# A change to a kernel

A Trainium2 kernel in raw Bass. Each change is traced through the code before it is run; then its result is given, and at the end why.

## The inputs

From the reference program:

~~~python
D_MODEL = 2048
BATCH = 1
SEQ = 256
DEPTH = 2
HEAD_DIM = 128
EPS = 1e-6
DN_QK_HEADS = 8
DN_V_HEADS = 16
DN_DK = 128
DN_DV = 128
DN_CONV = 4
DN_CHUNK = 64
SW_HEADS = 8
SW_PATTERNS = ((128, 1), (512, 4), (2048, 16))
SW_GROUPS = 3
SW_BLOCK = 128
ROPE_THETA = 500000.0
ROPE_DIM = HEAD_DIM // 4
SC_WIDTH = 3072
SC_CONV = 3
A_Q = DN_QK_HEADS * DN_DK
A_K = DN_QK_HEADS * DN_DK
A_V = DN_V_HEADS * DN_DV
A_Z = A_V
B_Q = SW_GROUPS * SW_HEADS * HEAD_DIM
B_K = SW_HEADS * HEAD_DIM
B_V = SW_HEADS * HEAD_DIM
B_Z = B_V
HYB_IN = A_Q + A_K + A_V + A_Z + 2 * DN_V_HEADS + B_Q + B_K + B_V + B_Z
HYB_MIX = A_V + B_V
N_EVEN = (DEPTH + 1) // 2
N_ODD = DEPTH // 2
DEPTH_2 = 1
SSM_WIDTH = D_MODEL // 2
SSM_GROUP = 16
SSM_GROUPS = SSM_WIDTH // SSM_GROUP
SSM_STATE = 64
DT_MIN = 0.001
DT_MAX = 0.1
ATTN_HEADS = 8
ATTN_WIDTH = ATTN_HEADS * HEAD_DIM
MOBA_BLOCK = 256
MOBA_TOPK = 3
Q_BLOCK = 128
REL_BUCKETS = 32
REL_MAX_DIST = 128
D_FF = 4 * D_MODEL
N_MOD = 6
NEG_INF = -1e30
def setup_inputs(seed=0):
    out = dict(first_inputs(seed))
    for name, value in second_inputs(seed + 1).items():
        if name != "x":
            out[name + "_2"] = value
    return out
def setup_inputs(seed=0):
    import zlib
    import numpy as np
    out = dict(_drawn_inputs(seed))
    spreads = {}
    factors = {'rel_bias_2': 3.609,
     'norm_mix_g_2': 8.0,
     'ssm_a_re_2': 64.0,
     'ssm_a_im_2': 64.0,
     'ssm_log_dt_2': 64.0,
     'ssm_b_re_2': 64.0,
     'ssm_b_im_2': 64.0,
     'ssm_c_re_2': 64.0,
     'ssm_c_im_2': 64.0,
     'w_glu_2': 2.712,
     'b_glu_2': 61.92,
     'norm_mlp_g_2': 6.132,
     'norm_final_g_2': 7.811}
    for name, (base, spread) in spreads.items():
        noise = np.random.default_rng([zlib.crc32(name.encode()), seed]).standard_normal(out[name].shape)
        drawn = base * np.exp(spread * noise) if base else spread * noise
        out[name] = __import__('jax').numpy.asarray(drawn.astype(out[name].dtype))
    for name, factor in factors.items():
        out[name] = (out[name] * factor).astype(out[name].dtype)
    return out
~~~

## The kernel

This version passes the check below. Parts that the changes do not touch are left out, as marked.

~~~python
import math
import numpy as np
import concourse.bass as bass
from concourse import mybir
P = 128
T = 256
D = 2048
KC = D // P
EPS = 1e-6
NEG = -1e30
F32 = mybir.dt.float32
F32R = mybir.dt.float32r
# ... lines 13 to 16 left out
V_HEADS = 16
# ... lines 18 to 26 left out
SLAB_N = 4
SLAB = SLAB_K * SLAB_N * P
# ... lines 29 to 34 stand in the diff
N_HYB = QK_HEADS * HYB_GROUPS_PER_HEAD
OUT_A_K, OUT_B_K = 16, 8
# ... lines 37 to 46 left out
CONST_WIDTHS = [
    ("ident", 128), ("upper", 128), ("ones", 128),
# ... lines 49 to 55 stand in the diff
    at, out = 0, {}
    for name, w in widths:
# ... lines 58 to 68 left out
def program(nc, stack, ins, out_d):
    base0 = 16512
    top = [base0]
    named = [0]
    def place(name, shape, dt=F32):
        n = 4
        for s in shape[1:]:
            n *= s
        n = (n + 31) // 32 * 32
        t = nc.alloc_sbuf_tensor_at(name, list(shape), dt, offset=top[0])
        top[0] += n
        assert top[0] <= 229368, (name, top[0])
        return t
# ... lines 82 to 85 left out
    xs = place("xs", [P, KC, 2 * T], F32R)
# ... lines 87 to 94 left out
    rn = place("rn", [P, 8])
    mhalf = place("mhalf", [P, 8])
    dnh = place("dnh", [P, 8])
    hid_at = top[0]
# ... lines 99 to 115 left out
    ident, upper, ones = C("ident"), C("upper"), C("ones")
    top[0] = arena + 16384
# ... lines 118 to 120 left out
    top[0] = arena
    hyc = place("hyc", [P, HYC_N])
    def H(name):
        at, w = HYC[name]
        return hyc[:, at:at + w]
    cb = place("cb", [P, 4, 4 + T])
    qkv = place("qkv", [P, 4, T])
# ... lines 128 to 132 left out
    gB = place("gB", [P, 4, P])
    eg = place("eg", [P, 2, P])
# ... lines 135 to 141 stand in the diff
    Xm = place("Xm", [P, 4, 64])
    vn0 = place("vn0", [P, 2, P])
# ... lines 144 to 147 left out
    gsel = place("gsel", [P, 4])
    gcum = place("gcum", [P, V_HEADS, 2])
    gnat = place("gnat", [P, V_HEADS, 2])
    ngcum = place("ngcum", [P, V_HEADS, 2])
    beta = place("beta", [P, V_HEADS, 2])
    bhalf = place("bhalf", [P, V_HEADS, 2])
    bexp = place("bexp", [P, V_HEADS, 2])
# ... lines 155 to 161 stand in the diff
    vnat = place("vnat", [P, T])
    bzs = place("bzs", [P, T])
    bth = place("bth", [P, T])
    yb = place("yb", [P, T])
# ... lines 166 to 174 stand in the diff
    uu = place("uu", [P, 4, T])
    pc = place("pc", [P, 4, 2 + T])
    yv = place("yv", [P, 4, T])
    sth = place("sth", [P, 4, T])
    sc_end = top[0]
    top[0] = x_at - 4 * (4 * SLAB + 512)
    ada_at = top[0]
# ... lines 182 to 184 left out
    top[0] = arena2
# ... lines 186 to 203 left out
    top[0] = hid_at
# ... lines 205 to 211 left out
    top[0] = hid_at + 24 * 2 * T * 4
# ... lines 213 to 225 left out
    top[0] = second
# ... lines 227 to 229 left out
    top[0] = hid_at + 24 * 2 * T * 4
# ... lines 231 to 240 left out
    top[0] = toep_at
    ATT_BUFS = ((qvs, mSb, mPT, mvn, my, msm), (place("qvs1", [P, 2, T]), place("mSb1", [P, 384]),
                place("mPT1", [P, 384]), place("mvn1", [P, T]), place("my1", [P, T]), place("msm1", [P, 8])))
    top[0] = second
# ... lines 245 to 249 left out
    def sem(name):
        return stack.enter_context(nc.semaphore(name))
    G = [stack.enter_context(nc.psum_tensor(f"gemm{n}", [P, 512], F32)) for n in range(4)]
    ps0, ps1, ps2, ps3 = [stack.enter_context(nc.psum_tensor(f"side{n}", [P, 512], F32)) for n in range(4)]
# ... lines 254 to 265 left out
    norm_sq, norm_sum, norm_var, norm_rn, norm_bc = (sem("norm_" + n) for n in ("sq", "sum", "var", "rn", "bc"))
# ... lines 267 to 270 left out
    def S(name):
        if name not in Z:
            Z[name] = sem(name)
        return Z[name]
    def wait_lo(eng, q, slot):
        wait(eng, lo_ready[slot], q + 1)
    def walk(q0, nslabs, split, hook=None, slot0=0, pool=POOL_REST, after=None):
        for sl in range(nslabs):
            nxt = sl + AHEAD
            split(q0 + nxt // RING, nxt % RING, pool if after is None or nxt < nslabs else after)
            if hook is not None:
                hook(slot0 + 2 * sl)
                hook(slot0 + 2 * sl + 1)
    Q_OUTA = N_HYB * 2
# ... lines 285 to 301 left out
    G_MRG = G_QKV + 2
    G_WO = G_MRG + 12
# ... lines 304 to 315 stand in the diff
    ADA_2 = {2 * m: m for m in range(8)}
    ADA_3 = {3 * (m // 2) + m % 2: m for m in range(8)}
# ... lines 318 to 326 left out
    def four(ap):
        return ap.unsqueeze(1).to_broadcast([P, 4, ap.shape[1]])
    block = stack.enter_context(nc.Block())
    @block.sync
    def _(sp):
# ... lines 332 to 341 left out
        sp.dma_start(wab_at[:], ins["wab"]).then_inc(loads["hyb"], 16)
# ... lines 343 to 390 left out
    def _(pe):
        mm = nc.tensor.matmul
        def group(g, q0, nslabs, rhs, ready, hook=None, slot0=0):
            for sl in range(nslabs):
# ... lines 395 to 398 left out
                for n in range(SLAB_N):
                    if sl == 0:
                        wait(pe, bank_freed, 4 * g + n - 3)
                    for k in range(SLAB_K):
# ... lines 403 to 406 left out
                        mm(G[n][:, :], wh[:, slot, at:at + P], xk, start=first, stop=False,
                           skip_group_check=True)
                        op = mm(G[n][:, T:2 * T], wl[:, slot, at:at + P], xk[:, 0:T], start=False, stop=last,
                                skip_group_check=True)
# ... lines 411 to 423 left out
        def norm(n):
            wait(pe, norm_sq, SQ_BEFORE[n] + 4)
            for j in range(4):
                for c in range(2):
                    op = mm(ps0[:, c:c + 1], norm_bufs[n][0][:, j, c * P:(c + 1) * P], ones[:, 0:1],
                            start=(j == 0 and c == 0), stop=(j == 3), skip_group_check=True)
# ... lines 430 to 454 stand in the diff
                pe.wait_ge(S("d_sq"), it + 1)
                for a in range(2):
                    for c in range(2):
                        op = mm(ps0[:, 2 * a + c:2 * a + c + 1], sqq[:, a, c * P:(c + 1) * P], ones[:, 0:1],
                                start=True, stop=True)
                op.then_inc(S("p_norm"), 1)
# ... lines 461 to 477 stand in the diff
                pe.wait_ge(S("a_eg"), it + 1)
                for c in range(2):
                    nc.tensor.transpose(ps0[:, c * P:(c + 1) * P], qkv[:, 1, c * P:(c + 1) * P], ident)
                for j in range(4):
                    op = nc.tensor.transpose(ps1[:, j * P:(j + 1) * P],
                                             qkv[:, 2 + j // 2, (j % 2) * P:(j % 2 + 1) * P], ident)
                op.then_inc(S("p_nat"), 1)
            elif s == 4:
                pe.wait_ge(S("d_A"), it + 1)
                for j in range(4):
                    op = nc.tensor.transpose(ps2[:, j * P:(j + 1) * P], gB[:, j, :], ident)
                op.then_inc(S("p_AT"), 1)
            elif s < 23:
                lv, part = (s - 5) // 3 + 1, (s - 5) % 3
                b = 1 << lv
                if part == 0:
# ... lines 494 to 499 stand in the diff
                    op.then_inc(S("p_X"), 1)
                elif part == 1:
# ... lines 502 to 504 left out
                    for j in range(4):
                        op = mm(ps0[:, 256 + j * 64:256 + (j + 1) * 64], Em[:, j, :], Xm[:, j, :], start=True, stop=True)
# ... lines 507 to 539 left out
            elif s == 27:
                pe.wait_ge(S("a_o"), it + 1)
                for j in range(4):
                    op = mm(ps2[:, j:j + 1], sqo[:, j, :], ones[:, 0:1], start=True, stop=True)
                op.then_inc(S("p_osum"), 1)
# ... lines 545 to 576 stand in the diff
                pe.wait_ge(S("b_p"), it + 1)
                for j in range(3):
                    op = nc.tensor.transpose(ps3[:, j * P:(j + 1) * P], Pb[:, j * P:(j + 1) * P], ident)
                op.then_inc(S("bp_pt"), 1)
            elif k == 7:
                pe.wait_ge(S("b_pt"), it + 1)
                mm(ps3[:, 0:T], vnat[:, 0:P], PT[:, 0:T], start=True, stop=False, skip_group_check=True)
                mm(ps3[:, P:T], vnat[:, P:T], PT[:, T:T + P], start=False, stop=True,
                   skip_group_check=True).then_inc(S("bp_o"), 1)
        def heads(it):
            def hook(slot):
                if slot in DELTA_AT:
                    delta(DELTA_AT[slot], it)
                if slot in ATTN_AT:
                    attn(ATTN_AT[slot], it)
            return hook
# ... lines 593 to 595 left out
        for gi in range(3):
            group(gi, 2 * gi, 8, xs_of, xs_wait(0), lambda slot: gates(GATE_PE.get(slot)), 16 * gi)
# ... lines 598 to 606 left out
        for gi in range(3):
# ... lines 608 to 635 left out
        def ssm(j):
            def hook(slot):
# ... lines 638 to 664 left out
        mm(ps0[0:8, :], rel_sb[:, :], L("onehot")[0:32, :], start=True, stop=True).then_inc(S("tp_set"), 1)
# ... lines 666 to 668 left out
        for n in range(4):
            if n >= 1:
                pe.wait_ge(S("t_set"), n + 1)
            mm(ps0[:, :], L("flip"), toep[:, 2 * n:2 * n + 2, :], start=True, stop=True).then_inc(S("tp_set"), 1)
# ... lines 673 to 723 left out
    def _(act):
        A = nc.scalar.activation
        steps = [0]
        def link(op):
            steps[0] += 1
            op.then_inc(act_step, 1)
            act.wait_ge(act_step, steps[0])
# ... lines 731 to 733 left out
        def split(q, slot, _):
# ... lines 735 to 737 left out
            A(wh[:, slot, :], raw[:, slot, :], ACT.Copy).then_inc(hi_ready, 1)
        def evac(g, q_end):
            for n in range(SLAB_N):
# ... lines 741 to 745 left out
                A(tmp[:, n, :], G[n][:, T:2 * T], ACT.Copy).then_inc(tmp_ready, 1)
        def norm(n, m=None):
# ... lines 748 to 753 left out
            for q in range(4):
                act.wait_ge(norm_y, 4 * m + q + 1)
                o = xs[:, 4 * q:4 * q + 4, 0:T]
                if shift_of(n) is None:
                    A(o, y[:, :, :], ACT.Copy).then_inc(norm_hi, 1)
# ... lines 759 to 763 left out
        for slot in range(AHEAD):
            split(0, slot, POOL_ALL)
        norm(0, 0)
# ... lines 767 to 783 stand in the diff
            if slot == 26:
                act.wait_ge(S("d_conv"), h + 1)
                A(th[:, :, :], qkv[:, :, :], ACT.Tanh, scale=0.5).then_inc(S("a_tanh"), 1)
            elif slot == 30:
                act.wait_ge(S("d_silu"), h + 1)
                A(sqq[:, 0:2, :], qkv[:, 0:2, :], ACT.Square).then_inc(S("d_sq"), 1)
        def delta(s, it):
# ... lines 791 to 802 left out
            elif s == 3:
                act.wait_ge(S("p_nat"), it + 1)
                for j in range(4):
                    v, c = j // 2, j % 2
                    A(kb[:, j, :], ps0[:, c * P:(c + 1) * P], ACT.Copy, scale=bexp[:, 2 * it + v, c:c + 1])
                    A(rhsv[:, j, :], ps1[:, j * P:(j + 1) * P], ACT.Copy, scale=bhalf[:, 2 * it + v, c:c + 1])
# ... lines 809 to 814 stand in the diff
                A(Em[:, :, :], ps1[:, :], ACT.Copy).then_inc(S("a_E"), 1)
            elif s == 23:
                act.wait_ge(S("p_v0"), it + 1)
                A(vn0[:, :, :], ps2[:, 0:2 * P], ACT.Copy)
                A(wTn[:, :, :], ps2[:, 2 * P:4 * P], ACT.Copy, scale=-1.0).then_inc(S("a_v0"), 1)
            elif s == 26:
                act.wait_ge(S("p_o"), it + 1)
                A(osb[:, :, :], ps1[:, :], ACT.Copy)
                A(sqo[:, :, :], ps1[:, :], ACT.Square).then_inc(S("a_o"), 1)
            elif s == 28:
                act.wait_ge(S("ya"), it + 1)
                A(hid[:, bass.ds(2 * it, 2), 0:T], yh[:, :, :].rearrange("p j i -> p (j i)"), ACT.Copy
                  ).then_inc(S("ya_hi"), 1)
        def attn(k, it):
# ... lines 829 to 838 stand in the diff
                  accum_out=smx[:, 3:4]).then_inc(S("ba_e"), 1)
            elif k == 6:
                act.wait_ge(S("bp_pt"), it + 1)
                A(PT[:, :], ps3[:, 0:384], ACT.Copy).then_inc(S("b_pt"), 1)
            elif k == 7:
                act.wait_ge(S("yb"), it + 1)
                A(hid[:, 16 + it, 0:T], yb[:, :], ACT.Copy).then_inc(S("yb_hi"), 1)
        def heads(it):
            def hook(slot):
                if slot in DELTA_AT:
                    delta(DELTA_AT[slot], it)
                if slot in ATTN_AT:
                    attn(ATTN_AT[slot], it)
# ... lines 852 to 858 stand in the diff
            conv(slot, 0)
        def both(h):
            before = heads(h - 1)
            def hook(slot):
                before(slot)
                conv(slot, h)
            return hook
        hyb(0, first_head)
# ... lines 867 to 873 stand in the diff
                act.dma_start(x[:], ins["x"]).then_inc(loads["xback"], 16)
            evac(G_OUTA + gi, Q_OUTA + 2 * gi + 2)
        with act.Fori(0, 4) as i:
            walk(Q_OUTB + i, 4, split)
# ... lines 878 to 880 left out
        with act.Fori(0, N_SC_ITER) as j:
# ... lines 882 to 887 left out
            A(hid[:, bass.ds(4 * j, 4), 0:T], yv[:, :, :], ACT.Copy).then_inc(S("sc_hi"), 1)
# ... lines 889 to 906 left out
        def ssm(j):
            def hook(slot):
                if slot == 0:
                    A(bs[:, 0, :], bb1[:, bass.ds(j * P, P)], ACT.Copy)
                    A(bs[:, 1, :], bb2[:, bass.ds(j * P, P)], ACT.Copy).then_inc(S("m_bs"), 1)
# ... lines 912 to 918 left out
        with act.Fori(0, SSM_CHUNKS) as j:
# ... lines 920 to 926 left out
            A(hid2[:, 16 + j, 0:T], uT[:, j, :], ACT.Copy).then_inc(S("m_hi"), 1)
        for i in range(2):
# ... lines 929 to 935 left out
            A(hid2[:, 4 * i:4 * i + 4, 0:T], uT[:, 4 * i:4 * i + 4, :], ACT.Copy).then_inc(S("glu_hi"), 1)
# ... lines 937 to 955 left out
        with act.Fori(0, B_HEADS // 2) as pair:
            for s in range(2):
                h, qv = 2 * pair + s, ATT_BUFS[s][0]
                A(qv[:, 0, :], att[:, 3 * h, :], ACT.Copy, scale=DK_SCALE)
                A(qv[:, 1, :], att[:, 3 * h + 2, :], ACT.Copy).then_inc(S("t_qv"), 1)
# ... lines 961 to 968 left out
            for s in range(2):
                h, pt = 2 * pair + s, ATT_BUFS[s][2]
                act.wait_ge(S("tp_pt"), h + 1)
                A(pt[:, :], ATT_BANKS[s][2][:, 0:384], ACT.Copy).then_inc(S("t_pt"), 1)
            for s in range(2):
                h, yh_ = 2 * pair + s, ATT_BUFS[s][4]
                act.wait_ge(S("t_y"), h + 1)
                A(hid2[:, 8 + h, 0:T], yh_[:, :], ACT.Copy).then_inc(S("t_hi"), 1)
        with act.Fori(0, 4) as i:
# ... lines 978 to 989 left out
            A(hid2[:, bass.ds(16 + 4 * i, 4), 0:T], macc[:, :, :], ACT.Copy).then_inc(S("mrg_hi"), 1)
# ... lines 991 to 994 left out
        with act.Fori(0, FF_QUARTERS) as c:
            with act.Fori(0, 4) as i:
# ... lines 997 to 999 left out
                A(hid2[:, bass.ds(4 * i, 4), 0:T], mt[:, :, :], ACT.Copy).then_inc(S("ff_hi"), 1)
# ... lines 1001 to 1004 left out
    def _(pool):
        def split(q, slot, mine):
# ... lines 1007 to 1011 left out
            nc.gpsimd.tensor_tensor(wl[:, slot, :], raw[:, slot, :], wh[:, slot, :].bitcast(F32),
                                    ALU.subtract).then_inc(lo_ready[slot], 1)
        def norm(n):
            pool.wait_ge(norm_var, n + 1)
            nc.gpsimd.tensor_tensor(rn[:, 0:2], nrm[:, 0:2], mhalf[:, 0:2], ALU.pow).then_inc(norm_rn, 1)
        def heads(it):
# ... lines 1018 to 1024 stand in the diff
                elif s == 27:
                    pool.wait_ge(S("d_onrm"), it + 1)
# ... lines 1027 to 1047 stand in the diff
        norm(1)
        with pool.Fori(0, 48) as i:
            walk(Q_SC + i, 4, split)
        with pool.Fori(0, 12) as i:
            walk(Q_SCOUT + i, 4, split)
# ... lines 1053 to 1056 left out
        def tables(j):
            def hook(slot):
# ... lines 1059 to 1088 left out
    def _(dve):
        tt, ts, stt = nc.vector.tensor_tensor, nc.vector.tensor_scalar, nc.vector.scalar_tensor_tensor
        steps = [0]
        def link(op):
            steps[0] += 1
            op.then_inc(dve_step, 1)
            dve.wait_ge(dve_step, steps[0])
# ... lines 1096 to 1098 left out
        def split(q, slot, pools):
# ... lines 1100 to 1104 left out
            tt(wl[:, slot, :], raw[:, slot, :], wh[:, slot, :].bitcast(F32), ALU.subtract).then_inc(lo_ready[slot], 1)
# ... lines 1106 to 1108 left out
        def added(g):
            dve.wait_ge(bank_freed, 4 * g + 4)
# ... lines 1111 to 1117 left out
        def norm(n, m, w, into=None):
# ... lines 1119 to 1126 left out
            ts(nrm[:, 0:2], ps0[:, 0:2], 1.0 / D, EPS, ALU.mult, ALU.add).then_inc(norm_var, 1)
# ... lines 1128 to 1168 left out
        def hc(t):
            return t[:, :, :].rearrange("p h c -> p c h")
# ... lines 1171 to 1202 stand in the diff
            if slot in TAP_AT:
                tap = TAP_AT[slot]
                if tap == 0:
                    added(3 * h)
# ... lines 1207 to 1217 left out
            elif slot == 28:
                dve.wait_ge(S("a_tanh"), h + 1)
                stt(qkv[:, :, :], th[:, :, :], 1.0, qkv[:, :, :], ALU.add, ALU.mult).then_inc(S("d_silu"), 1)
        def delta(s, it):
            if s == 0:
                dve.wait_ge(S("p_norm"), it + 1)
                ts(nrm[:, 0:4], ps0[:, 0:4], 4 * EPS, None, ALU.add).then_inc(S("d_nrm"), 1)
                dve.wait_ge(S("a_z"), it + 1)
                stt(zs[:, :, :], th[:, 2:4, :], 1.0, zz[:, :, :], ALU.add, ALU.mult)
            elif s == 1:
                dve.wait_ge(S("p_bc"), it + 1)
                stt(qkv[:, 0, :], qkv[:, 0, :], DK_SCALE, ps0[:, 0:T], ALU.mult, ALU.mult)
                tt(qkv[:, 1, :], qkv[:, 1, :], ps0[:, T:2 * T], ALU.mult).then_inc(S("d_qk"), 1)
                pv = ps1[:, :].rearrange("p (j i) -> p j i", j=4)
                tt(gA[:, :, :], pv, four(H("mask_t")), ALU.add)
                tt(gB[:, :, :], pv, four(H("mask_s")), ALU.add).then_inc(S("d_gm"), 1)
            elif s == 2:
                dve.wait_ge(S("p_kk"), it + 1)
# ... lines 1236 to 1254 stand in the diff
                b = 1 << lv
                if part == 0:
                    dve.wait_ge(S("p_X"), 6 * it + lv)
                    mask = H("levels")[:, (lv - 1) * 64:lv * 64]
                    tt(Xm[:, :, :], ps0[:, 0:256].rearrange("p (j i) -> p j i", j=4), four(mask), ALU.mult
                       ).then_inc(S("d_X"), 1)
                elif part == 1:
                    dve.wait_ge(S("p_DX"), 6 * it + lv)
                    left = Dm[:, :, :].rearrange("p j (m two b) -> p j m two b", two=2, b=b)[:, :, :, 0, :]
                    pv = ps0[:, 256:512].rearrange("p (j m b) -> p j m b", j=4, b=b)
                    tt(left, pv, left, ALU.add).then_inc(S("d_D"), 1)
# ... lines 1266 to 1273 left out
            elif s == 27:
                dve.wait_ge(S("p_osum"), it + 1)
                ts(nrm[:, 4:8], ps2[:, 0:4], 1.0 / P, EPS, ALU.mult, ALU.add).then_inc(S("d_onrm"), 1)
            elif s == 28:
                dve.wait_ge(S("p_obc"), it + 1)
                yf = yh[:, :, :].rearrange("p j i -> p (j i)")
                link(stt(yf, osb[:, :, :].rearrange("p j i -> p (j i)"), dnh[:, 0:1], ps2[:, :], ALU.mult, ALU.mult))
                tt(yf, yf, zs[:, :, :].rearrange("p v i -> p (v i)"), ALU.mult).then_inc(S("ya"), 1)
                dve.wait_ge(S("ya_hi"), it + 1)
                yv2 = yh[:, :, :].rearrange("p (v c) i -> p v (c i)", v=2)
# ... lines 1284 to 1317 stand in the diff
                dve.wait_ge(S("b_p2"), 2 * it + 1)
                tt(Pb[:, :], Pb[:, :], Sb[:, 2, :], ALU.add).then_inc(S("b_p2"), 1)
# ... lines 1320 to 1322 left out
            elif k == 7:
                dve.wait_ge(S("bp_o"), it + 1)
                stt(yb[:, :], ps3[:, 0:T], 0.5, bzs[:, :], ALU.mult, ALU.mult).then_inc(S("yb"), 1)
# ... lines 1326 to 1328 left out
        def heads(it):
            def hook(slot):
                if slot in DELTA_AT:
                    delta(DELTA_AT[slot], it)
                if slot in ATTN_AT:
                    attn(ATTN_AT[slot], it)
# ... lines 1335 to 1341 stand in the diff
                           (zz[:, n, :] if n < 2 else bb[:, n - 2, :]) if gi == 1 else bb[:, n + 2, :])
                    add(g, n, out)
        def first_head(slot):
            gates(GATE_DVE.get(slot))
            conv(slot, 0)
        def both(h):
            before = heads(h - 1)
            def hook(slot):
                before(slot)
                conv(slot, h)
            return hook
        hyb(0, first_head)
        dve.wait_ge(loads["hyb"], 32)
        with dve.Fori(1, QK_HEADS) as h:
            restart()
# ... lines 1357 to 1363 stand in the diff
                ts(smx[:, 0:1], smx[:, 0:1], 0.0, None, ALU.mult).then_inc(S("first_done"), 1)
# ... lines 1365 to 1367 left out
        with dve.Fori(0, 4) as i:
            restart()
            walk(Q_OUTB + i, 4, split)
# ... lines 1371 to 1385 left out
        def ada(g, m):
            dve.wait_ge(ada_in[m % ADA_RING], 16 * (2 * g + m // ADA_RING + 1))
            for k in range(2):
# ... lines 1389 to 1393 left out
                else:
                    stt(aacc[:, :], src, w, aacc[:, :], ALU.mult, ALU.add).then_inc(S("ada_used"), 1)
                    dve.wait_ge(S("ada_used"), 8 * g + m + 1)
        def beside(g, at, first=0):
            def hook(slot):
# ... lines 1399 to 1401 left out
        def ada_out(g):
            dve.wait_ge(S("ada_sum"), g + 1)
            tt(mod[:, bass.ds(4 * g, 4)], ps2[:, 0:4], V("b_ada", 4 * g, 4), ALU.add).then_inc(S("ada_mod"), 1)
        with dve.Fori(0, N_SC_ITER) as j:
            restart()
            for gi in range(4):
# ... lines 1408 to 1425 left out
                elif gi == 3:
                    dve.wait_ge(S("sca_t"), j + 1)
                    link(stt(cc[:, :, :], sth[:, :, :], 1.0, cc[:, :, :], ALU.add, ALU.mult))
                    stt(yv[:, :, :], yv[:, :, :], 0.5, cc[:, :, :], ALU.mult, ALU.mult).then_inc(S("sc_y"), 1)
# ... lines 1430 to 1473 left out
        with dve.Fori(0, 4) as i:
# ... lines 1475 to 1479 left out
            tt(x[:, bass.ds(4 * i, 4), :], x[:, bass.ds(4 * i, 4), :], uu[:, :, :], ALU.add).then_inc(x_ready, 1)
# ... lines 1481 to 1550 left out
        def ssm(j):
            def hook(slot):
# ... lines 1553 to 1574 left out
        with dve.Fori(0, SSM_CHUNKS) as j:
# ... lines 1576 to 1581 left out
            stt(yt[:, :], uT[:, j, :], V("ssm_d", j, 1), ps2[:, 0:T], ALU.mult, ALU.add).then_inc(S("m_y"), 1)
# ... lines 1583 to 1605 left out
        tt(bvec[:, :], ps0[0:8, :], L("negrow")[0:8, :], ALU.add).then_inc(S("t_set"), 1)
# ... lines 1607 to 1681 left out
        with dve.Fori(0, FF_QUARTERS) as c:
            restart()
            link(nc.vector.memset(macc[:, :, :], 0.0))
            with dve.Fori(0, 4) as i:
# ... lines 1686 to 1690 left out
                stt(mt[:, :, :], fx[:, :, :], 0.0, fx[:, :, :], ALU.max, ALU.mult).then_inc(S("ff"), 1)
# ... lines 1692 to 1700 left out
def _pad_cols(a, n=P):
    out = np.zeros((n, a.shape[1]), np.float32)
    out[:a.shape[0]] = a
    return out
def constant_tables():
# ... lines 1706 to 1714 left out
    nm0 = -((r // 2 == c // 2) & (r == c + 1)).astype(f)
# ... lines 1716 to 1718 left out
    for window, dil in ((128, 1), (512, 4), (2048, 16)):
        rel = q - k
        ok = (rel >= 0) & (rel % dil == 0) & (rel <= window)
        m = np.where(ok, 0.0, NEG).astype(f)
        blocks += [m[0:P, 0:P], m[P:, 0:P], m[P:, P:]]
    half = 16
# ... lines 1725 to 1739 stand in the diff
    nf = np.maximum(n, 1).astype(f)
    large = 16 + (np.log(nf / f(16)) / f(math.log(128 / 16)) * f(16)).astype(np.int32)
    bucket = np.where(n < 16, n, np.minimum(large, 31))
    onehot = ((np.arange(32)[:, None] == bucket[None, :]) & (rel >= 0)[None, :]).astype(f)
    negrow = np.tile(np.where(rel >= 0, 0.0, NEG).astype(f)[None, :], (8, 1))
    top = (i < 64)
# ... lines 1746 to 1754 left out
        out.append(np.ascontiguousarray(np.concatenate([tabs[name] for name, _ in widths], 1), dtype=f))
# ... lines 1756 to 1763 left out
def lay_out(i):
# ... lines 1765 to 1768 left out
    for h in range(QK_HEADS):
        qkv = [h, 8 + h, 16 + 2 * h, 17 + 2 * h]
# ... lines 1771 to 1837 left out
~~~

## The check

Each version is built for the chip and then run in the instruction-level simulator with its race detector on. The run must end, and the outputs must be finite and agree with the reference within bounds. A version can fail by a data race, a semaphore race, a deadlock, NaN or inf, wrong values, a read of memory that it has not written, or a refusal by the build. The simulator fills memory that was never written with NaN and refuses most reads of bytes that still belong to an earlier tile.

## Change 1, to the kernel above

~~~diff
--- before.py
+++ after.py
@@ -29,6 +29,7 @@
 RING = 4
 AHEAD = 3
 POOL_ALL = (0, 1, 2, 3)
+POOL_NONE = ()
 POOL_REST = (1, 3)
 KSLABS = KC // SLAB_K
 HYB_GROUPS_PER_HEAD = 3
@@ -49,7 +50,7 @@
 ]
 HYB_CONST_WIDTHS = [
     ("mask_t", 128), ("mask_s", 128), ("nm0", 128), ("nm0t", 128), ("levels", 6 * 64),
-    ("att_mask", 3 * 384), ("cos", 256), ("sin", 256), ("rot", 32),
+    ("att_mask", 3 * 384), ("cos", 256), ("sin", 256), ("sel", 32),
 ]
 LATE_CONST_WIDTHS = [("flip", 128), ("onehot", 512), ("negrow", 512), ("emask", 8), ("sgn", 1), ("nsgn", 1)]
 def offsets(widths):
@@ -135,7 +136,6 @@
     kb = place("kb", [P, 4, P])
     kd = place("kd", [P, 2, P])
     rhsv = place("rhsv", [P, 4, P])
-    wab_off = top[0]
     AT = place("AT", [P, 4, P])
     Dm = place("Dm", [P, 4, P])
     Em = place("Em", [P, 4, P])
@@ -155,7 +155,7 @@
     kdecf = place("kdecf", [P, V_HEADS, 2])
     gt = place("gt", [P, 6, 2 * V_HEADS])
     bb = place("bb", [P, 6, T])
-    rb = place("rb", [32, 2, T])
+    rb = nc.alloc_sbuf_tensor_at("rb", [32, 4, T], F32, offset=top[0])
     Sb = place("Sb", [P, PATTERNS, 384])
     Pb = place("Pb", [P, 384])
     PT = place("PT", [P, 384])
@@ -166,9 +166,10 @@
     smx = place("smx", [P, 8])
     osb, sqo = AT, Dm
     yh = kb
-    wab_at = nc.alloc_sbuf_tensor_at("wab", [P, KC, 32], F32, offset=wab_off)
-    wabh = nc.alloc_sbuf_tensor_at("wabh", [P, KC, 32], F32R, offset=wab_off + 2048)
-    wabl = nc.alloc_sbuf_tensor_at("wabl", [P, KC, 32], F32R, offset=wab_off + 4096)
+    gates_at = hid_at + 8 * 2 * T * 4
+    wab2 = nc.alloc_sbuf_tensor_at("wab2", [P, KC, P], F32R, offset=gates_at)
+    wab_at = nc.alloc_sbuf_tensor_at("wab", [P, KC, 32], F32, offset=gates_at + KC * P * 4)
+    gsum = nc.alloc_sbuf_tensor_at("gsum", [64, 2 * T], F32, offset=gates_at + KC * (P + 32) * 4)
     top[0] = arena
     top[0] = arena
     cc = place("cc", [P, 4, T])
@@ -304,12 +305,13 @@
     G_FF = G_WO + 4
     assert Q_END * 4 == ins["stream"].shape[0] - RING
     DELTA_AT = {1 + int(s * 1.55): s for s in range(29)}
-    ATTN_AT = {**{3 + 4 * k: k for k in range(8)}, 25: 8}
+    ATTN_AT = {3: 0, 6: 1, 11: 2, 16: 3, 21: 4, 26: 5, 31: 6, 36: 7}
+    HALVES = [*range(16, 32), *range(0, 16)]
     outa_chunks = list(range(0, 12)) + list(range(16, 20))
     outb_chunks = list(range(12, 16)) + list(range(20, 24))
     TAP_AT = {17: 0, 19: 1, 21: 2, 23: 3}
-    GATE_PE, GATE_ACT = {33: 0, 39: 1}, {18: 0, 35: 1, 37: 2, 41: 3}
-    GATE_DVE = {20: 0, 34: 1, 36: 2, 38: 3, 40: 4, 42: 5}
+    GATE_PE, GATE_ACT = {24: 0, 31: 1, 39: 2}, {12: 0, 35: 1, 37: 2, 41: 3}
+    GATE_DVE = {14: 0, 27: 1, 34: 2, 36: 3, 38: 4, 40: 5, 42: 6}
     TABLE_AT = {s: g for g, s in enumerate((0, 1, 3, 4, 6, 8, 9, 11))}
     SCAN_AT = {s: g for g, s in enumerate((2, 3, 5, 6, 8, 10, 11, 13))}
     SUM_AT = {5: (0,), 6: (1,), 8: (2,), 10: (3,), 11: (4,), 13: (5,), 15: (6, 7)}
@@ -430,25 +432,29 @@
             op.then_inc(norm_sum, 1)
             wait(pe, norm_rn, n + 1)
             for c in range(2):
-                op = mm(ps1[:, c * P:(c + 1) * P], rn[:, c:c + 1].to_broadcast([P, P]), ident, start=True, stop=True)
+                op = nc.tensor.transpose(ps1[:, c * P:(c + 1) * P], rn[:, c:c + 1].to_broadcast([P, P]), ident)
             op.then_inc(norm_bc, 1)
         def gates(step):
             if step == 0:
+                pe.wait_ge(S("l_half"), 2)
                 pe.wait_ge(S("gate_dve"), 1)
-                for c in range(2):
-                    for k in range(KC):
-                        lh = xs[:, k, c * P:(c + 1) * P]
-                        ll = xs[:, k, T + c * P:T + (c + 1) * P]
-                        o = ps0[:, 32 * c:32 * c + 32]
-                        mm(o, lh, wabh[:, k, :], start=(k == 0), stop=False, skip_group_check=True)
-                        mm(o, lh, wabl[:, k, :], start=False, stop=False, skip_group_check=True)
-                        op = mm(o, ll, wabh[:, k, :], start=False, stop=(k == KC - 1), skip_group_check=True)
+                for k in range(KC):
+                    op = mm(ps0[:, :], wab2[:, k, :], xs[:, k, :], start=(k == 0), stop=(k == KC - 1))
                 op.then_inc(S("gate_pe"), 1)
             elif step == 1:
-                pe.wait_ge(S("gate_dve"), 4)
+                pe.wait_ge(S("gate_dve"), 2)
                 for c in range(2):
-                    mm(ps1[:, 16 * c:16 * c + 16], upper, gnat[:, :, c], start=True, stop=True)
-                    op = mm(ps1[:, 32 + 16 * c:48 + 16 * c], ones, gnat[:, :, c], start=True, stop=True)
+                    o = ps1[:, 32 * c:32 * c + 32]
+                    mm(o, gsum[0:64, c * P:(c + 1) * P], H("sel")[0:64, :], start=True, stop=False,
+                       skip_group_check=True)
+                    op = mm(o, gsum[0:32, T + c * P:T + (c + 1) * P], H("sel")[0:32, :], start=False, stop=True,
+                            skip_group_check=True)
+                op.then_inc(S("gate_pe"), 1)
+            elif step == 2:
+                pe.wait_ge(S("gate_dve"), 5)
+                for c in range(2):
+                    mm(ps0[:, 16 * c:16 * c + 16], upper, gnat[:, :, c], start=True, stop=True)
+                    op = mm(ps0[:, 32 + 16 * c:48 + 16 * c], ones, gnat[:, :, c], start=True, stop=True)
                 op.then_inc(S("gate_pe"), 1)
         def delta(s, it):
             if s == 0:
@@ -461,17 +467,15 @@
             elif s == 1:
                 pe.wait_ge(S("l_rn"), it + 1)
                 for j in range(4):
-                    mm(ps0[:, j * P:(j + 1) * P], rn[:, j:j + 1].to_broadcast([P, P]), ident, start=True, stop=True)
+                    nc.tensor.transpose(ps0[:, j * P:(j + 1) * P], rn[:, j:j + 1].to_broadcast([P, P]), ident)
                 for j in range(4):
-                    op = mm(ps1[:, j * P:(j + 1) * P], gsel[:, j:j + 1].to_broadcast([P, P]), upper,
-                            start=True, stop=True)
+                    op = nc.tensor.transpose(ps1[:, j * P:(j + 1) * P], gsel[:, j:j + 1].to_broadcast([P, P]), ident)
                 op.then_inc(S("p_bc"), 1)
             elif s == 2:
                 pe.wait_ge(S("d_qk"), it + 1)
                 for c in range(2):
-                    kc_ = qkv[:, 1, c * P:(c + 1) * P]
-                    mm(ps2[:, c * P:(c + 1) * P], kc_, kc_, start=True, stop=True)
-                    op = mm(ps2[:, (2 + c) * P:(3 + c) * P], kc_, qkv[:, 0, c * P:(c + 1) * P], start=True, stop=True)
+                    qk_ = ps2[:, :].rearrange("p (a c i) -> p a c i", a=2, c=2)[:, :, c, :]
+                    op = mm(qk_, qkv[:, 1, c * P:(c + 1) * P], qkv[:, 0:2, c * P:(c + 1) * P], start=True, stop=True)
                 op.then_inc(S("p_kk"), 1)
             elif s == 3:
                 pe.wait_ge(S("d_gm"), it + 1)
@@ -494,6 +498,7 @@
                     wait(pe, S("d_D"), 7 * it + lv)
                     if lv == 1:
                         pe.wait_ge(S("a_nat"), it + 1)
+                        pe.wait_ge(S("a_AT"), it + 1)
                     for j in range(4):
                         left = Dm[:, j, :].rearrange("p (m two b) -> p m two b", two=2, b=b)[:, :, 0, :]
                         op = mm(ps0[:, j * 64:(j + 1) * 64], AT[:, j, :], left, start=True, stop=True)
@@ -545,32 +550,26 @@
             elif s == 28:
                 pe.wait_ge(S("l_orn"), it + 1)
                 for j in range(4):
-                    op = mm(ps2[:, j * P:(j + 1) * P], rn[:, 4 + j:5 + j].to_broadcast([P, P]), ident,
-                            start=True, stop=True)
+                    op = nc.tensor.transpose(ps2[:, j * P:(j + 1) * P], rn[:, 4 + j:5 + j].to_broadcast([P, P]), ident)
                 op.then_inc(S("p_obc"), 1)
         def attn(k, it):
-            if k < 2:
+            if k == 1:
                 pe.wait_ge(bank_freed, 12 * it + 12)
-                if k == 1:
-                    pe.wait_ge(S("b_rope"), 2 * it + 1)
-                mm(ps3[0:32, :], H("rot"), bb[:, 2 * k:2 * k + 2, :], start=True, stop=True
-                   ).then_inc(S("bp_rope"), 1)
-            elif k == 2:
-                pe.wait_ge(S("b_rope"), 2 * it + 2)
                 for c in range(2):
                     op = nc.tensor.transpose(ps3[:, c * P:(c + 1) * P], bb[:, 4, c * P:(c + 1) * P], ident)
                 op.then_inc(S("bp_vn"), 1)
-            elif k == 3:
+            elif k == 2:
                 pe.wait_ge(S("b_vn"), it + 1)
+                pe.wait_ge(S("b_rope"), it + 1)
                 for a in range(PATTERNS):
                     op = mm(ps3[:, a * P:(a + 1) * P], bb[:, a, 0:P], bb[:, 3, 0:P], start=True, stop=True)
                 op.then_inc(S("bp_s"), 1)
-            elif k == 4:
+            elif k == 3:
                 pe.wait_ge(S("b_s"), 3 * it + 1)
                 for a in range(2):
                     op = mm(ps3[:, a * T:(a + 1) * T], bb[:, a, P:T], bb[:, 3, :], start=True, stop=True)
                 op.then_inc(S("bp_s"), 1)
-            elif k == 5:
+            elif k == 4:
                 pe.wait_ge(S("b_s"), 3 * it + 2)
                 mm(ps3[:, 0:T], bb[:, 2, P:T], bb[:, 3, :], start=True, stop=True).then_inc(S("bp_s"), 1)
             elif k == 6:
@@ -767,17 +766,17 @@
         def gates(step):
             if step == 0:
                 act.wait_ge(loads["hyb"], 32)
-                A(wabh[:, :, :], wab_at[:, :, :], ACT.Copy).then_inc(S("gate_act"), 1)
+                A(wab2[:, :, 0:32], wab_at[:, :, :], ACT.Copy).then_inc(S("gate_act"), 1)
             elif step == 1:
-                act.wait_ge(S("gate_dve"), 2)
+                act.wait_ge(S("gate_dve"), 3)
                 A(gt[:, 1, :], gt[:, 0, :], ACT.Exp, scale=-1.0).then_inc(S("gate_act"), 1)
                 A(gt[:, 3, :], gt[:, 2, :], ACT.Exp, scale=-1.0).then_inc(S("gate_act"), 1)
                 A(gt[:, 5, :], V("a_log"), ACT.Exp).then_inc(S("gate_act"), 1)
             elif step == 2:
-                act.wait_ge(S("gate_dve"), 3)
+                act.wait_ge(S("gate_dve"), 4)
                 A(gt[:, 3, :], gt[:, 3, :], ACT.Ln).then_inc(S("gate_act"), 1)
             elif step == 3:
-                act.wait_ge(S("gate_dve"), 5)
+                act.wait_ge(S("gate_dve"), 6)
                 A(bexp[:, :, :], gcum[:, :, :], ACT.Exp).then_inc(S("gate_act"), 1)
                 A(kdecf[:, :, :], kdecf[:, :, :], ACT.Exp).then_inc(S("gate_act"), 1)
         def conv(slot, h):
@@ -809,6 +808,9 @@
                 for v in range(2):
                     op = A(kd[:, v, :], ps0[:, 0:P], ACT.Copy, scale=kdecf[:, 2 * it + v, 0:1])
                 op.then_inc(S("a_nat"), 1)
+            elif s == 4:
+                act.wait_ge(S("p_AT"), it + 1)
+                A(AT[:, :, :], ps2[:, :], ACT.Copy).then_inc(S("a_AT"), 1)
             elif 5 <= s < 23 and (s - 5) % 3 == 2:
                 lv = (s - 5) // 3 + 1
                 act.wait_ge(S("p_E"), 6 * it + lv)
@@ -829,10 +831,10 @@
             if k == 0:
                 act.wait_ge(bank_freed, 12 * it + 12)
                 A(bth[:, :], bb[:, 5, :], ACT.Tanh, scale=0.5).then_inc(S("ba_z"), 1)
-            elif k == 2:
+            elif k == 1:
                 act.wait_ge(S("bp_vn"), it + 1)
                 A(vnat[:, :], ps3[:, 0:T], ACT.Copy).then_inc(S("b_vn"), 1)
-            elif k == 5:
+            elif k == 4:
                 act.wait_ge(S("b_mx"), it + 1)
                 A(Sb[:, :, 0:P], Sb[:, :, 0:P], ACT.Exp, bias=smx[:, 0:1], accum_out=smx[:, 2:3])
                 A(Sb[:, :, P:3 * P], Sb[:, :, P:3 * P], ACT.Exp, bias=smx[:, 1:2],
@@ -852,7 +854,7 @@
             return hook
         def hyb(h, hook=None):
             for gi in range(3):
-                walk(6 * h + 2 * gi, 8, split, hook, 16 * gi, POOL_ALL)
+                walk(6 * h + 2 * gi, 8, split, hook, 16 * gi, POOL_NONE)
                 evac(3 * h + gi, 6 * h + 2 * gi + 2)
         def first_head(slot):
             gates(GATE_ACT.get(slot))
@@ -867,7 +869,7 @@
         with act.Fori(1, QK_HEADS) as h:
             hyb(h, both(h))
         for gi in range(4):
-            walk(Q_OUTA + 2 * gi, 8, split, heads(7) if gi < 3 else None, 16 * gi, POOL_ALL,
+            walk(Q_OUTA + 2 * gi, 8, split, heads(7) if gi < 3 else None, 16 * gi, POOL_NONE,
                  None if gi < 3 else POOL_REST)
             if gi == 3:
                 act.wait_ge(S("first_done"), 1)
@@ -1018,7 +1020,7 @@
             def hook(slot):
                 s = DELTA_AT.get(slot)
                 if s == 0:
-                    nc.gpsimd.tensor_copy(gsel[:, :], gcum_g(it))
+                    nc.gpsimd.tensor_copy(gsel[:, :], gcum[:, bass.ds(2 * it, 2), :])
                     pool.wait_ge(S("d_nrm"), it + 1)
                     nc.gpsimd.tensor_tensor(rn[:, 0:4], nrm[:, 0:4], mhalf[:, 0:4], ALU.pow
                                             ).then_inc(S("l_rn"), 1)
@@ -1027,21 +1029,20 @@
                     nc.gpsimd.tensor_tensor(rn[:, 4:8], nrm[:, 4:8], mhalf[:, 4:8], ALU.pow
                                             ).then_inc(S("l_orn"), 1)
             return hook
-        def gcum_g(it):
-            return gnat[:, bass.ds(2 * it, 2), :]
         nc.gpsimd.memset(mhalf[:, :], -0.5).then_inc(S("l_half"), 1)
-        pool.wait_ge(S("l_half"), 1)
+        nc.gpsimd.memset(wab2[:, :, 64:P], 0.0).then_inc(S("l_half"), 1)
+        pool.wait_ge(S("l_half"), 2)
         for slot in range(AHEAD):
             split(0, slot, POOL_ALL)
         norm(0)
         for gi in range(3):
-            walk(2 * gi, 8, split, pool=POOL_ALL)
-        pool.wait_ge(S("gate_pe"), 2)
+            walk(2 * gi, 8, split, pool=POOL_NONE)
+        pool.wait_ge(S("gate_dve"), 6)
         with pool.Fori(1, QK_HEADS) as h:
             for gi in range(3):
-                walk(6 * h + 2 * gi, 8, split, heads(h - 1), 16 * gi, POOL_ALL)
+                walk(6 * h + 2 * gi, 8, split, heads(h - 1), 16 * gi, POOL_NONE)
         for gi in range(4):
-            walk(Q_OUTA + 2 * gi, 8, split, heads(7) if gi < 3 else None, 16 * gi, POOL_ALL,
+            walk(Q_OUTA + 2 * gi, 8, split, heads(7) if gi < 3 else None, 16 * gi, POOL_NONE,
                  None if gi < 3 else POOL_REST)
         with pool.Fori(0, 4) as i:
             walk(Q_OUTB + i, 4, split)
@@ -1171,32 +1172,35 @@
         def gates(step):
             if step == 0:
                 dve.wait_ge(S("gate_act"), 1)
-                tt(wabl[:, :, :], wab_at[:, :, :], wabh[:, :, :].bitcast(F32), ALU.subtract
+                tt(wab2[:, :, 32:64], wab_at[:, :, :], wab2[:, :, 0:32].bitcast(F32), ALU.subtract
                    ).then_inc(S("gate_dve"), 1)
             elif step == 1:
                 dve.wait_ge(S("gate_pe"), 1)
-                pv = ps0[:, 0:64].rearrange("p (c a h) -> p c a h", c=2, a=2)
+                nc.vector.tensor_copy(gsum[:, :], ps0[0:64, :]).then_inc(S("gate_dve"), 1)
+            elif step == 2:
+                dve.wait_ge(S("gate_pe"), 2)
+                pv = ps1[:, 0:64].rearrange("p (c a h) -> p c a h", c=2, a=2)
                 link(nc.vector.tensor_copy(ch(0), pv[:, :, 0, :]))
                 link(tt(ch(4), pv[:, :, 1, :], V("dt_bias").rearrange("p (c h) -> p c h", c=2), ALU.add))
                 stt(gt[:, 2, :], gt[:, 4, :], -1.0, gt[:, 4, :], ALU.mult, ALU.max).then_inc(S("gate_dve"), 1)
-            elif step == 2:
+            elif step == 3:
                 dve.wait_ge(S("gate_act"), 4)
                 ts(gt[:, 3, :], gt[:, 3, :], 1.0, None, ALU.add).then_inc(S("gate_dve"), 1)
                 link(ts(gt[:, 1, :], gt[:, 1, :], 1.0, None, ALU.add))
                 link(nc.vector.reciprocal(gt[:, 1, :], gt[:, 1, :]))
                 link(nc.vector.tensor_copy(hc(beta), ch(1)))
                 link(ts(bhalf[:, :, :], beta[:, :, :], 0.5, None, ALU.mult))
-            elif step == 3:
+            elif step == 4:
                 dve.wait_ge(S("gate_act"), 5)
                 link(stt(gt[:, 4, :], gt[:, 4, :], 0.0, gt[:, 3, :], ALU.max, ALU.add))
                 stt(hc(gnat), ch(5), -1.0, ch(4), ALU.mult, ALU.mult).then_inc(S("gate_dve"), 1)
-            elif step == 4:
-                dve.wait_ge(S("gate_pe"), 2)
-                pg = ps1[:, 0:64].rearrange("p (a c h) -> p a c h", a=2, c=2)
+            elif step == 5:
+                dve.wait_ge(S("gate_pe"), 3)
+                pg = ps0[:, 0:64].rearrange("p (a c h) -> p a c h", a=2, c=2)
                 link(nc.vector.tensor_copy(hc(gcum), pg[:, 0]))
                 link(ts(ngcum[:, :, :], gcum[:, :, :], -1.0, None, ALU.mult))
                 tt(hc(kdecf), pg[:, 1], hc(gcum), ALU.subtract).then_inc(S("gate_dve"), 1)
-            elif step == 5:
+            elif step == 6:
                 dve.wait_ge(S("gate_act"), 7)
                 link(tt(bexp[:, :, :], bexp[:, :, :], beta[:, :, :], ALU.mult))
         def conv(slot, h):
@@ -1236,19 +1240,20 @@
                 dve.wait_ge(S("a_dec"), it + 1)
                 for j in range(4):
                     v, c = j // 2, j % 2
-                    stt(gB[:, j, :], ps2[:, c * P:(c + 1) * P], beta[:, 2 * it + v, c:c + 1], gB[:, j, :],
+                    stt(gB[:, j, :], ps2[:, (2 + c) * P:(3 + c) * P], beta[:, 2 * it + v, c:c + 1], gB[:, j, :],
                         ALU.mult, ALU.mult)
                 two = gA[:, :, :].rearrange("p (v c) i -> p v (c i)", v=2)
-                tt(two, ps2[:, 2 * P:4 * P].unsqueeze(1).to_broadcast([P, 2, 2 * P]), two, ALU.mult)
+                tt(two, ps2[:, 0:2 * P].unsqueeze(1).to_broadcast([P, 2, 2 * P]), two, ALU.mult)
                 tt(qe[:, :, :], qkv[:, 0, P:T].unsqueeze(1).to_broadcast([P, 2, P]), eg[:, :, :], ALU.mult
                    ).then_inc(S("d_A"), 1)
+            elif s == 3:
+                dve.wait_ge(S("d_A"), it + 1)
+                link(tt(Dm[:, :, :], gB[:, :, :], four(H("nm0")), ALU.mult))
+                tt(Dm[:, :, :], Dm[:, :, :], four(ident), ALU.add)
             elif s == 4:
                 dve.wait_ge(S("p_AT"), it + 1)
                 pv = ps2[:, :].rearrange("p (j i) -> p j i", j=4)
-                nc.vector.tensor_copy(AT[:, :, :], pv)
-                tt(Dm[:, :, :], gB[:, :, :], four(H("nm0")), ALU.mult)
                 link(tt(Em[:, :, :], pv, four(H("nm0t")), ALU.mult))
-                tt(Dm[:, :, :], Dm[:, :, :], four(ident), ALU.add)
                 tt(Em[:, :, :], Em[:, :, :], four(ident), ALU.add).then_inc(S("d_D"), 1)
             elif 5 <= s < 23:
                 lv, part = (s - 5) // 3 + 1, (s - 5) % 3
@@ -1284,34 +1289,33 @@
                 low(hid[:, bass.ds(2 * it, 2), T:2 * T], yv2, hid[:, bass.ds(2 * it, 2), 0:T]
                     ).then_inc(S("ya_lo"), 1)
         def attn(k, it):
-            if k < 2:
-                dve.wait_ge(S("bp_rope"), 2 * it + k + 1)
-                two = bb[0:32, 2 * k:2 * k + 2, :]
-                cosb, sinb = (H(n)[0:32, :].unsqueeze(1).to_broadcast([32, 2, T]) for n in ("cos", "sin"))
-                tt(rb[:, :, :], ps3[0:32, :].rearrange("p (a i) -> p a i", a=2), sinb, ALU.mult)
-                tt(two, two, cosb, ALU.mult).then_inc(S("b_cos"), 1)
-                dve.wait_ge(S("b_cos"), 2 * it + k + 1)
-                tt(two, two, rb[:, :, :], ALU.add).then_inc(S("b_rope"), 1)
-                if k == 0:
-                    dve.wait_ge(S("ba_z"), it + 1)
-                    stt(bzs[:, :], bth[:, :], 1.0, bb[:, 5, :], ALU.add, ALU.mult)
-            elif k in (3, 4, 5):
-                dve.wait_ge(S("bp_s"), 3 * it + k - 2)
+            if k == 0:
+                added(3 * it + 2)
+                qk = bb[0:32, 0:4, :]
+                cosb, sinb = (H(n)[0:32, :].unsqueeze(1).to_broadcast([32, 4, T]) for n in ("cos", "sin"))
+                link(nc.vector.stream_shuffle(rb[:, :, :], qk, HALVES))
+                tt(qk, qk, cosb, ALU.mult)
+                link(tt(rb[:, :, :], rb[:, :, :], sinb, ALU.mult))
+                tt(qk, qk, rb[:, :, :], ALU.add).then_inc(S("b_rope"), 1)
+                dve.wait_ge(S("ba_z"), it + 1)
+                stt(bzs[:, :], bth[:, :], 1.0, bb[:, 5, :], ALU.add, ALU.mult)
+            elif k in (2, 3, 4):
+                dve.wait_ge(S("bp_s"), 3 * it + k - 1)
                 m = H("att_mask").rearrange("p (a i) -> p a i", a=3)
-                if k == 3:
+                if k == 2:
                     sel, pv = (slice(0, 3), slice(0, P)), ps3[:, 0:384].rearrange("p (a i) -> p a i", a=3)
-                elif k == 4:
+                elif k == 3:
                     sel, pv = (slice(0, 2), slice(P, 3 * P)), ps3[:, :].rearrange("p (a i) -> p a i", a=2)
                 else:
                     sel, pv = (slice(2, 3), slice(P, 3 * P)), ps3[:, 0:T].unsqueeze(1)
                 stt(Sb[:, sel[0], sel[1]], pv, DK_SCALE, m[:, sel[0], sel[1]], ALU.mult, ALU.add
                     ).then_inc(S("b_s"), 1)
-                if k == 5:
+                if k == 4:
                     dve.wait_ge(S("b_s"), 3 * it + 3)
                     nc.vector.tensor_reduce(smx[:, 0:1], Sb[:, :, 0:P], AX.XY, ALU.max, negate=True)
                     nc.vector.tensor_reduce(smx[:, 1:2], Sb[:, :, P:3 * P], AX.XY, ALU.max, negate=True
                                             ).then_inc(S("b_mx"), 1)
-            elif k == 8:
+            elif k == 5:
                 dve.wait_ge(S("ba_e"), it + 1)
                 nc.vector.reciprocal(smx[:, 4:6], smx[:, 2:4])
                 tt(Pb[:, :], Sb[:, 0, :], Sb[:, 1, :], ALU.add).then_inc(S("b_p2"), 1)
@@ -1335,7 +1339,7 @@
             return hook
         def hyb(h, hook=None):
             for gi in range(3):
-                walk(6 * h + 2 * gi, 8, split, hook, 16 * gi, POOL_ALL)
+                walk(6 * h + 2 * gi, 8, split, hook, 16 * gi, POOL_NONE)
                 g = 3 * h + gi
                 for n in range(4):
                     out = (cb[:, n, 4:4 + T] if gi == 0 else
@@ -1357,7 +1361,7 @@
             hyb(h, both(h))
         restart()
         for gi in range(4):
-            walk(Q_OUTA + 2 * gi, 8, split, heads(7) if gi < 3 else None, 16 * gi, POOL_ALL,
+            walk(Q_OUTA + 2 * gi, 8, split, heads(7) if gi < 3 else None, 16 * gi, POOL_NONE,
                  None if gi < 3 else POOL_REST)
             if gi == 3:
                 dve.wait_ge(S("ya_lo"), 8)
@@ -1725,15 +1729,12 @@
     inv = np.power(f(500000.0), -np.arange(half, dtype=f) * f(2.0) / f(32))
     ang = (np.arange(T, dtype=f)[:, None] * inv[None, :]).astype(f)
     cos, sin = np.cos(ang).astype(f).T, np.sin(ang).astype(f).T
-    rot = np.zeros((32, 32), f)
-    for d in range(half):
-        rot[d + half, d] = -1.0
-        rot[d, d + half] = 1.0
+    sel = (np.arange(64)[:, None] % 32 == np.arange(32)[None, :]).astype(f)
     hyc = {
         "mask_t": np.where(c >= r, 0.0, NEG).astype(f), "mask_s": np.where(c < r, 0.0, -NEG).astype(f),
         "nm0": nm0, "nm0t": nm0.T, "levels": np.concatenate(levels, 1),
         "att_mask": np.concatenate(blocks, 1), "cos": _pad_cols(np.concatenate([cos, cos])),
-        "sin": _pad_cols(np.concatenate([sin, sin])), "rot": _pad_cols(rot),
+        "sin": _pad_cols(np.concatenate([-sin, sin])), "sel": _pad_cols(sel),
     }
     rel = 255 - np.arange(512)
     n = np.maximum(rel, 0)
~~~

### Trace

1. Hunks in the diff's order.
- `POOL_NONE = ()`; table `rot` becomes `sel`, width 32; `wab_off` goes.
- `rb` becomes [32,4,T] at `top[0]` without advancing it, so it lies under `Sb`.
- `wab2`, `wab`, `gsum` lie at `hid_at`+16384.
- `ATTN_AT` and the gate slots are rescheduled; `HALVES` is added.
- PE: broadcast products become transposes, the gate product has three steps, `p_kk` has two matmuls, a wait on `a_AT` is added, and attention loses its rope matmuls.
- ACT: `wab2` hi, gate thresholds, a copy of `AT` at s 4, attention indices.
- Pool: `gsel` from `gcum`, second `l_half`, wait `gate_dve` 6, no splits in the heads.
- DVE: gates 0..6, halves of `ps2` swapped, `Dm` at s 3, shuffle rope, attention indices.
- Host tables: signed `sin`, `sel`.

2. Do `rb` and `Sb` collide? `rb` is 4·256·4 = 4096 bytes, `Sb` 3·384·4 = 4608, so `Pb` is untouched. `rb` is written and read only at k 0. `Sb` is first written at k 2, behind `bp_s`, which PE issues after `b_rope`. The previous head's `Sb` writer on ACT signals `ba_e`, awaited by DVE at k 5, before the next k 0. Ordered both ways.

3. Who writes `wab2` before PE reads it? Columns 0:32 come from ACT (`gate_act` 1), 32:64 from DVE (`gate_dve` 1), 64:128 from Pool's memset. PE waits `l_half` 2 and `gate_dve` 1. The bytes run over 8192+2048+2048 = 12288, that is hid chunks 8 to 13. Chunk 8 is first written at it 4, long after head 0's gates. Whether norm 0's buffers lie there is in left-out lines; nothing printed shows an overlap.

4. Is the gate value right? `ps0` rows 0:32 hold hi·x_hi and hi·x_lo; rows 32:64 hold lo·x_hi and lo·x_lo. `sel` over 64 rows adds hi·x_hi and lo·x_hi; over 32 rows of columns T: it adds hi·x_lo. These are the same three terms as before. The c=1 start clears bits of `ps1`, but c=0 is already complete.

5. Gate counts. DVE slots 14, 27, 34, 36, 38, 40 raise `gate_dve` 1..6. PE slots 24, 31, 39 wait 1, 2, 5. ACT slots 35, 37, 41 wait 3, 4, 6; `gate_act` reaches 4, 5, 7, as DVE 36, 38, 42 want. Every wait looks to an earlier slot. No cycle.

6. Can delta(0,0) overwrite `ps0` before DVE gate step 5 reads it? PE at group 3 waits `bank_freed` 4·3+n−3, so 9 for n=0, and DVE's release of group 2 follows slot 40. DVE's split at slab 5 also follows it. Closed.

7. Does moving splits to DVE stall? At slab sl DVE splits slab sl+3, whose slot is that of slab sl−1. PE finishes sl−1 using hooks up to 2sl−1, which DVE has already issued. ACT's split runs in the same position. `lo_ready[1]` passes from Pool (q 0) to DVE (q 1) with PE's use between them, and returns to Pool after OUTA through the `after` tuple that all three engines share. The inner split waits are left out.

8. Pool is no longer throttled by splits: can it overwrite `gsel` early? Its last wait of a head is `d_onrm` it+1, which follows PE's s 27, hence PE's s 1 read. The first copy follows `gate_dve` 6, after `gcum`.

9. Transposes. A broadcast column transposed gives out[m,n] = rn[n], equal to the old product with `ident`. For `gsel`, cumsum through `upper` becomes the transpose of `gcum`, itself upper·gnat; same values.

10. `p_kk`. The view puts a=0 (q) at columns c·128 and a=1 (k) at 256+c·128. DVE reads (2+c)·P for `gB` (kk) and 0:2P for `gA` (kq). Consistent.

11. `AT` on ACT, `Dm` at s 3. `osb` is `AT`, read by DVE at the prior s 28; ACT's write waits `p_AT`, which follows `d_A`, later on DVE. `sqo` is `Dm`, and its PE read precedes `p_osum`, awaited by DVE. PE level 1 waits both `d_D` and `a_AT`, so `ps2` too is safe from its next writer. `Em` is linked, and the second `Dm` add precedes the `d_D` increment on the same engine.

12. At s 4 ACT and DVE both read `ps2` after `p_AT`, unordered. Is that a fault? The Trainium skill's PSUM page says two engines on one bank and quadrant collide on silicon, reads against reads included. No bytes are written, so no data race follows from it. The check is the simulator with its race detector, and whether that detector counts two reads is not shown. PE's separate waits on `d_gm` and `a_eg` before overwriting `ps1` suggest DVE and ACT already read `ps1` side by side, though ACT's lines are left out. This stays open as a risk.

13. Rope. `HALVES` gives rb[p] = x[p+16] for p<16, else x[p−16]; with −sin on the first half this equals the old `rot`. The shuffle is linked before `qk` is rewritten, and the linked `rb` product covers the unlinked cosine product. All operands start at partition 0.

14. Attention counts. `bp_s` is awaited at 3it+1, +2, +3 for k 2, 3, 4, matching PE. `ps3` at k 1 follows `bank_freed` 12it+12, which DVE raises after the prior head's k 7 at slot 36. `bb` rows 0 and 1 are rewritten after slot 31, while the last read is at slot 16. Pb work at slot 26 precedes PE at 31.

15. Forecast: counts, values and aliases close. The riskiest new access is ACT's copy of `ps2` into `AT` beside DVE's read; `pe.wait_ge(S("a_AT"), it + 1)` closes its hazard with PE. The remaining doubt is the read-read bank overlap, then the unseen norm buffers. A pass is the more likely result.

Verdict before the run: it passes the check (chance of passing: 72 in 100).

### Result

The version was refused by the build.

~~~text
AssertionError: memset: ap has dtype dt.float32r, which MEMSET cannot write (the compiler back end fails NEFF generation with NCC_IXCG864, an ISA check); memset a float32 bitcast of the access pattern instead, ap.bitcast(dt.float32), which fills it with the constant's float32 bits (a float32r matmul truncates the low 12 mantissa bits of whatever the tile holds)
  line 1835, in kernel: program(nc, stack, ins, out)
  line 1006, in program: @block.gpsimd
  line 1033, in _: nc.gpsimd.memset(wab2[:, :, 64:P], 0.0).then_inc(S("l_half"), 1)
~~~

## Trying a fix

The message names a memset on Pool whose access pattern has dtype `float32r`, which MEMSET cannot write. The line is `nc.gpsimd.memset(wab2[:, :, 64:P], 0.0).then_inc(S("l_half"), 1)`. The change placed `wab2` as `[P, KC, P]` in `F32R` and added this memset for the 64 columns that neither ACT (0:32) nor DVE (32:64) fills. Step 3 counted the memset as a writer but did not test its dtype. The columns must still be written, since the gate product loads all 128 of `wab2[:, k, :]`. A repair can write the same bytes through a `float32` view; zero has the same bits in both types, so `wab2` stays `F32R` for the matmul. The other printed memsets fill `mhalf`, placed as `F32`, and `macc`, likely `F32`, whose line is unchanged.

~~~diff
--- before.py
+++ after.py
@@ -1031,5 +1031,5 @@
             return hook
         nc.gpsimd.memset(mhalf[:, :], -0.5).then_inc(S("l_half"), 1)
-        nc.gpsimd.memset(wab2[:, :, 64:P], 0.0).then_inc(S("l_half"), 1)
+        nc.gpsimd.memset(wab2[:, :, 64:P].bitcast(F32), 0.0).then_inc(S("l_half"), 1)
         pool.wait_ge(S("l_half"), 2)
         for slot in range(AHEAD):
~~~

The view names the same bytes at the same element size, and the kernel already reads `wab2[:, :, 0:32].bitcast(F32)` in this form. No count or space total moves, and PE still waits for `l_half` 2. The build stopped early in the Pool block, so a later fault may have been hidden: the `stream_shuffle` operands, the broadcast transposes, or an overlap of `wab2` with norm buffers in left-out lines. A pass is somewhat more likely than not. Chance of passing: 66 in 100.

The patched version failed with a data race.

~~~text
PsumBankConflict: PSUM bank conflict (core 0): DVE READ(side2) and the earlier Activation READ(side2) both use PSUM bank 6, partitions 0-31, and nothing orders them: the earlier instruction is Activation instruction #79 and engine DVE is only synchronized with Activation instructions through #77. Two engines may not access one 2048-byte PSUM bank within the same 32-partition quadrant at the same time, reads included and whether or not their bytes overlap (here partitions 0-127 on Activation and 0-127 on DVE): the bank is one single-ported RAM per partition and the hardware does not arbitrate. On trn2 the NEFF runs to completion and NRT reports TRAINIUM_NC_ERROR_TYPE_PSUM_COLLISION (NRT_EXEC_COMPLETED_WITH_ERR, code 1004), a colliding read can return corrupted data and a colliding Activation or DVE write is mostly dropped; measured for every pairing of a PE write, an Activation read or write and a DVE read or write in one block, clean across quadrants and across banks. Order the two with a semaphore wait, or put them on different banks. (neuron-cc's scheduler fences such pairs, in a p
~~~

### A second try, on top of the first

The first try's fault is gone: the build accepts the memset, and the run now shows the risk that step 12 left open. The message names two reads of `side2`, which is `ps2`, bank 6, on all 128 partitions. At `delta` step 4 ACT copies `ps2` into `AT`, and DVE multiplies the same bank by `nm0t` into `Em`. Both wait only for `p_AT`, so nothing orders them. Before the change DVE did both reads; moving the copy to ACT set this off. The numbers #79 and #77 are Activation's; the message breaks off after them. The reads share a bank, so a repair can order them. A DVE wait on `a_AT`, which ACT already raises with its copy, keeps the copy on ACT and adds no semaphore.

~~~diff
--- before.py
+++ after.py
@@ -1253,4 +1253,5 @@
             elif s == 4:
                 dve.wait_ge(S("p_AT"), it + 1)
+                dve.wait_ge(S("a_AT"), it + 1)
                 pv = ps2[:, :].rearrange("p (j i) -> p j i", j=4)
                 link(tt(Em[:, :, :], pv, four(H("nm0t")), ALU.mult))
~~~

ACT raises `a_AT` when its read of `ps2` has ended, so DVE's read comes after it. ACT's copy needs only `p_AT`, which follows `d_A` from DVE's step 2, so no cycle arises in the printed lines. The next head's `a_AT` follows a later `d_A`, hence this wait. Hidden faults remain possible in later code, such as `stream_shuffle` or the attention order, but the other printed bank reads in the new schedule look ordered. Chance of passing: 77 in 100.

The patched version passed the check.

The run passed, so both faults are gone in the check; it was not run on a chip. The `a_AT` wait cures the bank overlap by putting DVE's read after ACT's, and keeps the copy on ACT. DVE's `p_AT` wait is now implied by `a_AT`, and PE's `a_AT` wait by `d_D`, which DVE raises later; by the printed order both could go. The first try's word on `macc` is a guess at a left-out line.

## Why change 1 failed

The first rule comes from the build's message: MEMSET cannot write an access pattern of dtype float32r. Before the change no printed memset had such a target: `mhalf` is `F32` by the default of `place`, and the float32r gate weights `wabh` and `wabl` were written by a copy and a subtraction. Zero has no mantissa bits to lose, so the truncation that the message names does not change the filled columns.

The second rule comes from the run's message and the Trainium skill's PSUM page: two engines may not use one bank and quadrant at the same time, two reads included. Before the change DVE made both the `AT` copy and the `Em` product, so one engine made both reads and the rule on two engines did not apply. Moving the copy to ACT took that away, and PE's wait on `a_AT` orders PE with ACT, not DVE with ACT. DVE's own wait on `a_AT` orders the two reads.

On a chip. The build refuses this version, so no program exists and nothing reaches a chip.

The trace in hindsight. Step 3 asked who fills `wab2` and where it lies, but never set the operand's dtype against the instruction. The diff gives both halves, in two hunks: `F32R` in the allocation, and the memset of `wab2[:, :, 64:P]` without a bitcast. The kernel's habit of `wh[:, slot, :].bitcast(F32)` marked the dtype as something to check; there it is on a read, so the write rule itself had to be known.

Step 12 found the second fault and named the rule, but left it open as a risk. Its inference that no data race follows because no bytes are written is false for this check, which refuses two unordered reads of one bank and quadrant as well. Its guess that ACT and DVE already read `ps1` side by side rested on left-out lines. The first version had passed the same check, which speaks against such an unordered pair.

Step 11's waits hold for PE and the next writer of `ps2`, but they do not order the two readers. Step 15 named ACT's copy of `ps2` as the riskiest access, rightly, yet closed only its hazard with PE; it missed the memset.

To carry over. When a change adds a memset of a tile declared float32r, check that the access pattern is bitcast to float32 first; knowing who writes the bytes does not show that the instruction may write that dtype. When a change moves one of two accesses to the same PSUM bank and quadrant to another engine, order the two, even if both are reads: a wait by the next writer does not do it.
